# A change to a kernel

A Trainium2 kernel in raw Bass. Each change is traced through the code before it is run; then its result is given, and at the end why.

## The inputs

From the reference program:

~~~python
D_MODEL = 1024
BATCH = 1
SEQ = 1024
DEPTH = 1
DEC_BATCH = 1
DEC_SEQ = 64
PAST_LEN = 2048
CHUNK = 64
HEAD_DIM = 64
N_HEADS_A = 8
N_IDX_HEADS = 8
IDX_DIM = 64
TOPK_MAX = 256
N_HEADS_B = 8
N_KV_B = 2
GROUP_B = N_HEADS_B // N_KV_B
WINDOW = 128
WINDOW_CHUNKS = WINDOW // CHUNK
NUM_BUCKETS = 32
MAX_DISTANCE = 1024
D_FF = 4 * D_MODEL
EPS = 1e-6
Q_BLOCK = 128
NEG_INF = -1e30
WIDTH_A = N_HEADS_A * HEAD_DIM
WIDTH_B = N_HEADS_B * HEAD_DIM
SPLITS = (WIDTH_A, HEAD_DIM, HEAD_DIM, N_IDX_HEADS * IDX_DIM, IDX_DIM, N_IDX_HEADS,
          WIDTH_B, N_KV_B * HEAD_DIM, N_KV_B * HEAD_DIM, D_MODEL, D_MODEL)
IN_COLS = sum(SPLITS)
kernel_name = 'hybrid_stream_dsa_swa_step'
_drawn_inputs = setup_inputs
def setup_inputs(seed: int = 0) -> dict:
    key = jax.random.key(seed)
    ks = jax.random.split(key, 24)
    f32 = jnp.float32
    def nrm(k, shape, s):
        return jax.random.normal(k, shape, f32) * s
    w_c = min(WINDOW, PAST_LEN)
    return {
        'x_prompt': nrm(ks[0], (BATCH, SEQ, D_MODEL), 1.0),
        'x_sample': nrm(ks[1], (DEC_BATCH, DEC_SEQ, D_MODEL), 1.0),
        'cache_k_a': nrm(ks[2], (DEPTH, DEC_BATCH, PAST_LEN, HEAD_DIM), 1.0),
        'cache_v_a': nrm(ks[3], (DEPTH, DEC_BATCH, PAST_LEN, HEAD_DIM), 1.0),
        'cache_kidx': nrm(ks[4], (DEPTH, DEC_BATCH, PAST_LEN, IDX_DIM), 1.0),
        'cache_k_win': nrm(ks[5], (DEPTH, DEC_BATCH, w_c, N_KV_B, HEAD_DIM), 1.0),
        'cache_v_win': nrm(ks[6], (DEPTH, DEC_BATCH, w_c, N_KV_B, HEAD_DIM), 1.0),
        'c_prompt': nrm(ks[7], (BATCH, D_MODEL), 1.0),
        'c_sample': nrm(ks[8], (DEC_BATCH, D_MODEL), 1.0),
        'w_ada': nrm(ks[9], (DEPTH, D_MODEL, 6 * D_MODEL), 0.5 * D_MODEL ** -0.5),
        'b_ada': nrm(ks[10], (DEPTH, 6 * D_MODEL), 0.02),
        'g_norm1': 1.0 + nrm(ks[11], (DEPTH, D_MODEL), 0.05),
        'w_in': nrm(ks[12], (DEPTH, D_MODEL, IN_COLS), D_MODEL ** -0.5),
        'w_oa': nrm(ks[13], (DEPTH, WIDTH_A, D_MODEL), WIDTH_A ** -0.5),
        'w_ob': nrm(ks[14], (DEPTH, WIDTH_B, D_MODEL), WIDTH_B ** -0.5),
        'w_out': nrm(ks[15], (DEPTH, D_MODEL, D_MODEL), D_MODEL ** -0.5),
        'sinks': nrm(ks[16], (DEPTH, N_HEADS_B), 1.0),
        'rel_table': nrm(ks[17], (NUM_BUCKETS, N_HEADS_A + N_HEADS_B), 0.5),
        'g_norm2': 1.0 + nrm(ks[18], (DEPTH, D_MODEL), 0.05),
        'w_up': nrm(ks[19], (DEPTH, D_MODEL, D_FF), D_MODEL ** -0.5),
        'w_down': nrm(ks[20], (DEPTH, D_FF, D_MODEL), D_FF ** -0.5),
        'g_final': 1.0 + nrm(ks[21], (D_MODEL,), 0.05),
    }
def setup_inputs(seed=0):
    import zlib
    import numpy as np
    out = dict(_drawn_inputs(seed))
    spreads = {}
    factors = {'cache_k_a': 3.769,
     'cache_v_a': 3.176,
     'cache_kidx': 3.468,
     'sinks': 22.651,
     'rel_table': 4.677}
    for name, (base, spread) in spreads.items():
        noise = np.random.default_rng([zlib.crc32(name.encode()), seed]).standard_normal(out[name].shape)
        drawn = base * np.exp(spread * noise) if base else spread * noise
        out[name] = jnp.asarray(drawn.astype(out[name].dtype))
    for name, factor in factors.items():
        out[name] = (out[name] * factor).astype(out[name].dtype)
    return out
~~~

## The kernel

This version passes the check below. Parts that the changes do not touch are left out, as marked.

~~~python
from contextlib import ExitStack, contextmanager
import concourse.bass as bass
from concourse import mybir
F32 = mybir.dt.float32
F32R = mybir.dt.float32r
I32 = mybir.dt.int32
ALU = mybir.AluOpType
ACT = mybir.ActivationFunctionType
AX = mybir.AxisListType.X
P = 128
DM = 1024
SEQ = 1024
DEC = 64
PAST = 2048
CHUNK = 64
HD = 64
# ... lines 17 to 24 left out
TOK = SEQ + DEC
KT = DM // P
NT = 9
NBLK = SEQ // P
SKEYS = PAST + DEC
GROUPS = [(0, 364), (364, 362), (726, 362)]
ACTW = KT * TOK
REL0 = SKEYS
RELS = SKEYS + P
NBANK = 6
T_QA, T_KV, T_QI, T_KI, T_QB, T_KB, T_VB, T_GATE, NTILE = 0, 4, 5, 9, 10, 14, 15, 16, 32
SEL_BLOCKS = list(range(2, NBLK))
# ... lines 37 to 42 left out
SEL_W = _o + SKEYS
NSEL = len(SEL_BLOCKS) + 1
# ... lines 45 to 48 left out
SEL_BITS = 32
# ... lines 50 to 79 left out
        for pair in range(4):
# ... lines 81 to 110 left out
def hybrid_step(nc, x_prompt, x_sample, cache_k_a, cache_v_a, cache_kidx, cache_k_win, cache_v_win,
# ... lines 112 to 115 left out
    with ExitStack() as ctx:
        ARENA, ARENA_AT = 53200, 16512
        ctx.enter_context(nc.sbuf_tensor("arena", [P, ARENA], F32))
        def at(name, shape, dt, off):
            size = 1
            for s in shape[1:]:
                size *= s
            assert off + size <= ARENA, name
            return nc.alloc_sbuf_tensor_at(name, shape, dt, offset=ARENA_AT + 4 * off)
        A, B, C = 0, 2 * ACTW, 4 * ACTW
        W = 5 * ACTW
        S = W + 6 * 1024
# ... lines 128 to 138 left out
        ident = keep("ident", [P, P])
# ... lines 140 to 195 left out
        qI_hl = [at(f"qI_hl{s}", [P, 2 * QTOK], F32R, B + 9088 + 2 * QTOK * s) for s in range(2)]
        cacheI = at("cacheI", [P, 16, 2, HD], F32, B + 12416)
        relu_d = [at(f"relu_d{s}", [P, 1024], F32, B + 14464 + 1024 * s) for s in range(2)]
        score = at("score", [P, SEL_W], F32, C)
        selmask = at("selmask", [P, SEL_W], F32R, C)
        over = at("over", [P, SKEYS], F32, B)
        tie = at("tie", [P, SKEYS], F32, B + 2112)
        rank = at("rank", [P, SKEYS], F32, B + 4224)
# ... lines 204 to 267 stand in the diff
            return psum_w[rows, 512 * b:512 * b + n]
        zT = nc.dram_tensor("zT_scratch", (NTILE * P, TOK), F32, kind="Internal")
        xTd = nc.dram_tensor("xT_scratch", (DM, TOK), F32, kind="Internal")
        relF = nc.dram_tensor("rel_bias_scratch", (16, RELS), F32, kind="Internal")
        names = {}
        def sem(name):
            if name not in names:
                names[name] = ctx.enter_context(nc.semaphore(name))
            return names[name]
# ... lines 277 to 353 left out
        def _(sp):
            jobs = Count()
            raw_in = sem("raw_in0"), sem("raw_in1")
            def twice(dst, make_src, signal):
                for half in range(2):
                    sp.dma_start(dst(slice(64 * half, 64 * half + 64)), make_src(half)).then_inc(signal, 16)
            sp.dma_start(ident[:, :], ident_in).then_inc(sem("ident_in"), 16)
# ... lines 361 to 363 left out
            for src, r0, n in ((b_ada, 0, 48), (g_norm1, 48, 8), (g_norm2, 56, 8), (c_prompt, 64, 8), (c_sample, 72, 8)):
                sp.dma_start(vec_rows[r0:r0 + n, :], bass.AP(src.tensor, 0, [[P, n], [1, P]])).then_inc(sem("vec_in"), 16)
            sp.dma_start(sink_b[:, :], bass.AP(sinks.tensor, 0, [[0, P], [1, 8]])).then_inc(sem("sink_in"), 16)
            def load_ada(n, slot):
                sp.dma_start(ada_w[slot][:, :, :],
                             bass.AP(w_ada.tensor, n * 512, [[6 * DM, P], [P * 6 * DM, KT], [1, 512]]))\
                    .then_inc(sem(f"ada_in{slot}"), 16)
# ... lines 371 to 387 left out
            def load_w(slot, srcs):
                sp.wait_ge(sem("w_split"), jobs.next())
                for dst, src in srcs:
                    sp.dma_start(dst, src).then_inc(raw_in[slot], 16)
# ... lines 392 to 398 left out
            def project(t0, trips):
                with loop(sp, trips, {jobs: 2}) as i:
                    for u in range(2):
                        load_in(t0, u, i)
# ... lines 403 to 413 left out
            sp.wait_ge(sem("h_lo_done"), NT)
# ... lines 415 to 419 left out
            stored = sem("out_stored")
            rows = lambda ap: ap[0, 0].rearrange("(t p) d -> p t d", p=P)
            sp.wait_ge(sem("kidx_done"), 1)
            sp.dma_start(rows(kidx_p), kidx_tok[:, 0:NBLK, :]).then_inc(stored, 16)
            sp.dma_start(kidx_s[0, 0], kidx_tok[0:DEC, NBLK, :]).then_inc(stored, 16)
            load_tile(IDX_TILES[3], 1)
            project(0, 2)
# ... lines 427 to 486 stand in the diff
                sp.dma_start(kB_raw[r, :, :], bass.AP(zT, T_KB * P * TOK, [[TOK, HD], [HD * TOK, 2], [1, TOK]]))\
                    .then_inc(sem("kB_in"), 16)
            sp.dma_start(vwin[:, :], wide(cache_v_win)).then_inc(sem("vwin_in"), 16)
            sp.wait_ge(sem("y_done"), NA)
            for half in range(2):
                r = slice(64 * half, 64 * half + 64)
                sp.dma_start(biasBS[r, :, :], bass.AP(relF, (8 + half) * RELS + REL0 - P - (DEC - 1),
                                                      [[1, DEC], [2 * RELS, 4], [1, 3 * CHUNK]])).then_inc(sem("biasBS_in"), 16)
# ... lines 495 to 535 left out
            sp.dma_start(xT[:, :, :], bass.AP(xTd, 0, [[TOK, P], [P * TOK, KT], [1, TOK]])).then_inc(sem("xT_in"), 16)
# ... lines 537 to 546 left out
            sp.dma_start(g_fin[:, :], bass.AP(g_final.tensor, 0, [[0, P], [1, DM]])).then_inc(sem("gfin_in"), 16)
            for t in range(NT):
                sp.wait_ge(sem("y_ready"), t + 1)
                dst = y_prompt[0, t * P:t * P + P, :] if t < NBLK else y_sample[0, :, :]
                sp.dma_start(dst, y_out[t % 2][0:(P if t < NBLK else DEC), :]).then_inc(sem(f"y_stored{t % 2}"), 16)
            sp.wait_ge(sem("y_stored0"), 16 * 5)
            sp.wait_ge(sem("y_stored1"), 16 * 4)
            sp.wait_ge(sem("out_stored"), 16 * 12)
        @block.gpsimd
        def _(pl):
            jobs = Count()
            raw_in = [Count(), Count()]
            hi_made = Count()
            pl.sem_inc(sem("w_split"), 2)
            def split(slot, dmas=1):
                j = jobs.next()
                pl.wait_ge(sem(f"raw_in{slot}"), raw_in[slot].next(16 * dmas))
                pl.wait_ge(sem("w_used"), j)
                pl.sem_inc(sem("split_begun"), 1)
                pl.tensor_copy(w_hi[slot][:, :], w_raw[slot][:, :]).then_inc(sem("w_hi_made"), 1)
                pl.wait_ge(sem("w_hi_made"), hi_made.next())
                pl.tensor_tensor(w_lo[slot][:, :], w_raw[slot][:, :], w_hi[slot][:, :].bitcast(F32),
                                 ALU.subtract).then_inc(sem("w_split"), 1)
# ... lines 570 to 575 left out
            for t in range(NT):
                n = P if t < NBLK else DEC
                pl.wait_ge(sem("h_hi_done"), t + 1)
                pl.tensor_tensor(h_lo[:, :, t * P:t * P + n], h_f[t % 2][:, :, 0:n],
                                 h_hi[:, :, t * P:t * P + n].bitcast(F32), ALU.subtract).then_inc(sem("h_lo_done"), 1)
            for n in range(1, 6):
                split(n % 2)
# ... lines 583 to 588 stand in the diff
                pl.tensor_tensor(q[64:P, :], q_raw[64:P, ::-1], q[64:P, :].bitcast(F32), ALU.subtract)\
                    .then_inc(sem("q_split"), 1)
                pl.wait_ge(sem("q_split"), hh + 1)
                if hh % 2 == 1:
                    pair = hh // 2
                    if pair >= 2:
                        pl.wait_ge(sem("piece_made"), through(starts[pair - 1]))
                    for half in range(2):
                        pl.tensor_copy(q_pair[pair_slot(pair)][:, 64 * half:64 * half + 64],
                                       q_hl[q_slot(hh - 1 + half)][:, 0:DEC].bitcast(F32)).then_inc(sem("q_pair_done"), 1)
                    pl.wait_ge(sem("q_pair_done"), hh + 1)
# ... lines 600 to 602 left out
            for k in range(1, KT, 2):
                pl.wait_ge(sem("h2_hi_done"), k + 1)
# ... lines 605 to 610 left out
        def _(pe):
            uses = Count()
            jobs = Count()
# ... lines 614 to 627 left out
            def start_job():
                pe.wait_ge(sem("w_split"), 2 + jobs.next())
            per = {jobs: 2, uses: 6}
            def project(trips):
                with loop(pe, trips, dict(per)) as i:
                    for u in range(2):
                        start_job()
                        for g, (c0, n) in enumerate(GROUPS):
                            group_product(u, KT, range(KT), slice(0, P), h_hi, h_lo, range(KT), c0, n, 3 * u + g, first=(g == 0))
# ... lines 637 to 646 left out
            pe.transpose(bank(7, 80), vec_rows[:, :], ident[0:80, 0:80]).then_inc(sem("vec_turned"), 1)
            pe.wait_ge(sem("silu_done"), 1)
            def ada(n, in_count, slot):
                pe.wait_ge(sem(f"ada_in{slot}"), in_count)
# ... lines 651 to 675 left out
            for t in range(NT):
# ... lines 677 to 680 left out
                for k in range(KT):
                    ins = pe.transpose(bank(2 + 2 * (t % 2), 1024)[:, k * P:k * P + n],
                                       x_tok[t % XRING][0:n, k * P:k * P + P], ident[0:n, 0:n])
                ins.then_inc(sem("xn_turned"), 1)
                if t + AHEAD < NT:
# ... lines 686 to 707 stand in the diff
                ins = pe.transpose(bank(0, 1152, slice(0, n))[:, t * P:t * P + HD + 8], z_out[0:HD + 8, 0, t * P:t * P + n],
                                   ident[0:HD + 8, 0:HD + 8])
            ins.then_inc(sem("kidx_turned"), 1)
            def beside_step(pr, step):
                g, k = divmod(step, KT)
                c0, m = GROUPS[g]
                slot = pr % 2
# ... lines 715 to 733 left out
            for n, (grp, h, _, c0, w) in enumerate(pieces):
# ... lines 735 to 743 left out
                for cc in range(0, w, 512):
                    wc = min(512, w - cc)
                    out = bank(2 * (n % 2) + cc // 512, wc)
                    for p in range(2):
# ... lines 748 to 751 left out
                        else:
                            keys = (kI_hi, kI_lo)[p][:, SEQ:TOK]
# ... lines 754 to 756 left out
                    beside_step(pr, step)
            pe.wait_ge(sem("relu_done"), NPIECE)
# ... lines 759 to 782 stand in the diff
                    pe.wait_ge(sem("q_pair_done"), 2 * (pair + 1))
                    queries = [q_pair[pair_slot(pair)][:, :]]
                else:
                    q0 = TOK - P - P * u["blk"]
                    hh = [8 * (u["br"] == "b") + h for h in u["heads"]]
                    pe.wait_ge(sem("q_split"), hh[-1] + 1)
                    queries = [q_hl[q_slot(h)][:, q0:q0 + P] for h in hh]
# ... lines 790 to 823 left out
            def values(u, kb):
                own = u["w"] - P * kb < P
                if u["br"] == "a":
                    tok = kv_tok[:, kb if u["blk"] is not None else NBLK, HD:P]
# ... lines 828 to 850 left out
            def turn_outputs(pair, part):
                pe.wait_ge(sem("y_done"), starts[pair + 1])
# ... lines 853 to 859 left out
            def ada_chunk(j):
                pe.wait_ge(sem(f"ada_c_in{j % 3}"), 16 * (j // 3 + 1))
                for k in range(KT):
                    ins = pe.matmul(ada_bank(j)[:, 256 + 2 * j:258 + 2 * j], ada_c[j % 3][:, k, :], siluT[:, k::KT],
                                    start=(k == 0), stop=(k == KT - 1))
                ins.then_inc(sem("ada_used"), 1)
            def weigh_all(u):
# ... lines 867 to 878 stand in the diff
                n = u["n"]
                pe.wait_ge(sem("probs_made"), n + 1)
                for g, _, tiles in u["groups"][:2]:
# ... lines 882 to 887 stand in the diff
                    weigh_all(u)
                for pair, part in turned_after(n):
                    turn_outputs(pair, part)
                if n + 1 == NA:
                    pe.wait_ge(sem("kwin_in"), 32)
                    pe.wait_ge(sem("piece_biased"), through(NA))
                    for g in range(2):
                        ins = pe.transpose(bank(0)[:, g * P:g * P + P], kwin_d[:, g, :, :].rearrange("p a d -> p (a d)"), ident[:, :])
# ... lines 896 to 961 left out
        def _(ac):
# ... lines 963 to 970 left out
            ac.dma_start(relF.ap(), bias_rows[:, :]).then_inc(sem("rel_stored"), 16)
# ... lines 972 to 1006 left out
            def z_tile(u, before, dst, select=False):
                ac.wait_ge(sem(f"z_stored{u}"), before)
                for g, (c0, n) in enumerate(GROUPS):
                    ac.wait_ge(sem("acc_full"), uses.next() + 1)
                    ac.activation(z_out[:, u, c0:c0 + n], bank(3 * u + g, n), ACT.Copy).then_inc(sem("bank_free"), 1)
                    if select and g != 1:
                        count_signs()
                ac.wait_ge(sem("bank_free"), uses.n + NBANK)
                ac.dma_start(dst, z_out[:, u, :]).then_inc(sem(f"z_stored{u}"), 16)
            def z_evacuate(t0, trips, select=False):
                with loop(ac, trips, {zs: 2, uses: 6, passes: 4 * select}) as i:
                    for u in range(2):
                        z_tile(u, zs.n * 8 + 16,
                               bass.AP(zT, i * (2 * P * TOK) + (t0 + u) * P * TOK, [[TOK, P], [1, TOK]]), select)
            def count_signs():
                ac.wait_ge(sem("thresh_ready"), passes.next())
# ... lines 1023 to 1026 left out
                ins.then_inc(sem("signs_counted"), 1)
            def keys_hi(dst, src, read, value, signal):
                ac.wait_ge(sem(read), value)
                ac.activation(dst, src, ACT.Copy, scale=HD ** -0.5).then_inc(sem(signal), 1)
            for g, (c0, n) in enumerate(GROUPS):
# ... lines 1032 to 1035 left out
                ac.activation(z_out[0:HD + 8, 0, c], bank(g, n, slice(0, HD + 8)), ACT.Copy).then_inc(sem("kI_hi_done"), 1)
# ... lines 1037 to 1056 left out
            for n, (grp, h, _, c0, w) in enumerate(pieces):
# ... lines 1058 to 1063 left out
                if n == LAST_SAMPLE + 2:
                    ac.wait_ge(sem("weighed"), LAST_SAMPLE + 1)
                    ac.activation(half_sum[0:DEC, :], score[DEC:P, SEL_SAMPLE:SEL_W], ACT.Copy).then_inc(sem("half_copied"), 1)
            for pr, g in beside_at.get(NPIECE, []):
                beside_out(pr, g)
            ac.wait_ge(sem("bank_free"), uses.n + NBANK)
            ac.dma_start(bass.AP(zT, T_KV * P * TOK, [[TOK, P], [1, TOK]]), z_out[:, 1, :]).then_inc(sem("z_stored1"), 16)
            zs.n = 2
# ... lines 1072 to 1086 stand in the diff
                    ac.wait_ge(sem("q_pair_done"), 2 * (hh // 2 - 1))
                    ac.wait_ge(sem("piece_made"), through(starts[hh // 2 - 1]))
                ac.activation(q_hl[q_slot(hh)][:, :], q_raw[:, ::-1], ACT.Copy).then_inc(sem("q_hi"), 1)
# ... lines 1090 to 1101 left out
            def copy_turned(g, before, n):
# ... lines 1103 to 1107 left out
                ac.activation(probT[1][:, 0:n], bank(5, n), ACT.Copy).then_inc(sem("turn_read1"), 1)
            def turn_hi(pair, part):
                br, m = divmod(pair, 4)
                if pair == 0 and part == 0:
                    ac.wait_ge(sem("out_stored"), 16 * 12)
                for g, tl in units[starts[pair + 1] - 1]["turn"][part:part + 1]:
                    c0, n = tl[0] * P, min(4 * P, TOK - tl[0] * P)
# ... lines 1115 to 1120 stand in the diff
            probs(units[1])
            for u in units:
                n = u["n"]
                for g, before, tiles in u["groups"][:2]:
# ... lines 1125 to 1130 stand in the diff
                    for half in range(2):
                        if n == starts[pair] + (3 if n < NA else 1) + 3 * half:
                            q_hi(2 * pair + 2 + half)
# ... lines 1134 to 1163 left out
            ac.activation(mid_rstd[0:DEC, NBLK:NT], mid_sq[0:DEC, NBLK:NT], ACT.Sqrt).then_inc(sem("sq_root"), 1)
            for k in range(KT):
# ... lines 1166 to 1173 left out
                ac.activation(h2_hi[:, k, :], h2_f[:, k % 2, :], ACT.Copy).then_inc(sem("h2_hi_done"), 1)
            us = Count()
            with loop(ac, 8, {us: 12}):
                for d in range(4):
                    for g, (c0, n) in enumerate(GROUPS):
                        s = (3 * d + g) % 2
                        ac.wait_ge(sem("u_relu_done"), us.next())
                        ac.activation(u_sq[:, s, 0:n], u_relu[:, s, 0:n], ACT.Square).then_inc(sem("u_squared"), 1)
                        ac.wait_ge(sem("u_squared"), us.n)
                        ac.activation(u_hi[:, d, c0:c0 + n], u_sq[:, s, 0:n], ACT.Copy).then_inc(sem("u_hi_done"), 1)
            def fin_square(t):
                n = P if t < NBLK else DEC
                ac.wait_ge(sem("fin_turned"), t + 1)
                ac.activation(y_sq[t % 2][0:n, :], bank(2 * (t % 4), 1024, slice(0, n)), ACT.Square,
                              accum_out=fin_sq[0:n, t:t + 1]).then_inc(sem("fin_squared"), 1)
            fin_square(0)
            for t in range(NT):
# ... lines 1191 to 1194 left out
                ac.activation(fin_rstd[0:n, t:t + 1], fin_sq[0:n, t:t + 1], ACT.Sqrt).then_inc(sem("fin_root"), 1)
        @block.vector
        def _(dv):
# ... lines 1198 to 1253 left out
            def keys_lo(dst, src, hi, made, value, signal):
                dv.wait_ge(sem(made), value)
                dv.scalar_tensor_tensor(dst, src, HD ** -0.5, hi.bitcast(F32), ALU.mult, ALU.subtract).then_inc(sem(signal), 1)
# ... lines 1257 to 1284 left out
            dv.tensor_copy(kidx_tok[0:DEC, NBLK, :], by_tile[0:DEC, NBLK, 0:HD]).then_inc(sem("w_tok_done"), 1)
# ... lines 1286 to 1317 left out
            with loop(dv, SEL_BITS, {chain: 5, passes: 1}):
                link(dv.tensor_scalar(cand[:, :], key_bits[:, :], bit[:, 0:1], None, ALU.bitwise_or))
                decode(thresh[:, :], cand[:, :]).then_inc(sem("thresh_ready"), 1)
                dv.wait_ge(sem("thresh_ready"), passes.next())
# ... lines 1322 to 1325 left out
                dv.wait_ge(sem("signs_counted"), passes.n)
# ... lines 1327 to 1357 left out
            for g in range(NSEL):
# ... lines 1359 to 1361 left out
                if g:
                    dv.wait_ge(sem("selected"), g)
# ... lines 1364 to 1366 left out
                link(dv.tensor_tensor_scan(rank[r, 0:w], tie[r, 0:w], tie[r, 0:w], 0.0, ALU.add, ALU.max))
                link(dv.scalar_tensor_tensor(tie[r, 0:w], rank[r, 0:w], need[r, g:g + 1], tie[r, 0:w], ALU.is_le, ALU.mult))
# ... lines 1369 to 1382 stand in the diff
                if u["br"] == "b":
                    dv.tensor_tensor(den[:, s, L], rsum[:, s, L], esink[:, s, L], ALU.add).then_inc(sem("den_made"), 1)
# ... lines 1385 to 1402 left out
                        dv.wait_ge(sem(f"biasA_in{h % 2}"), 16 * (u["pair"] + 1))
# ... lines 1404 to 1435 left out
            def copy_turned(g, before, n):
# ... lines 1437 to 1441 left out
                dv.tensor_copy(probT[0][:, 0:n], bank(4, n)).then_inc(sem("turn_read0"), 1)
            def turn_lo(pair, part):
                br, m = divmod(pair, 4)
                for g, tl in units[starts[pair + 1] - 1]["turn"][part:part + 1]:
                    c0, n = tl[0] * P, min(4 * P, TOK - tl[0] * P)
                    dv.wait_ge(sem("turn_hi"), 3 * pair + part + 1)
                    dv.tensor_tensor(blocks(y_lo[br][:, m, c0:c0 + n], n), forward(bank(4 + g % 2, n), n),
                                     blocks(y_hi[br][:, m, c0:c0 + n].bitcast(F32), n), ALU.subtract).then_inc(sem(f"turn_read{g % 2}"), 1)
            def normalised(u):
# ... lines 1451 to 1468 left out
                ins.then_inc(sem("y_done"), 1)
            biased(units[0])
            biased(units[1])
            for u in units:
# ... lines 1473 to 1475 left out
                denominator(u)
                if ahead(n):
# ... lines 1478 to 1483 stand in the diff
                    normalised(u if n < NA else units[n - 1])
                for pair, part in turned_after(n):
                    turn_lo(pair, part)
                if n + 1 == NA:
                    keys_lo(kB_lo[:, :, :], kB_raw[:, :, :], kB_hi[:, :, :], "kB_hi_done", 1, "kB_lo_done")
                    keys_lo(kBS_lo[:, :, :].rearrange("p g k -> p (g k)"), bank(0, 2 * P),
                            kBS_hi[:, :, :].rearrange("p g k -> p (g k)"), "kB_hi_done", 2, "kB_lo_done")
                    dv.wait_ge(sem("biasB_in"), 16)
# ... lines 1492 to 1538 left out
            dv.memset(sq_sum[:, :], 0.0).then_inc(sem("sq_added"), 2)
            squares = Count()
            with loop(dv, 4, {uses: 6, squares: 2}) as i:
                for u in range(2):
# ... lines 1543 to 1547 left out
                    dv.tensor_tensor(sq_sum[:, :], sq_sum[:, :], sq_tmp[:, u, :], ALU.add).then_inc(sem("sq_added"), 1)
# ... lines 1549 to 1556 left out
            dv.reciprocal(mid_rstd[0:DEC, NBLK:NT], mid_rstd[0:DEC, NBLK:NT]).then_inc(sem("mid_rstd_made"), 1)
# ... lines 1558 to 1562 left out
            for k in range(KT):
# ... lines 1564 to 1566 left out
                dv.tensor_tensor(h2_n[:, k % 2, :], xT[:, k, :], bank(5, TOK), ALU.mult).then_inc(sem("h2_scaled"), 1)
# ... lines 1568 to 1625 left out
~~~

## The check

Each version is built for the chip and then run in the instruction-level simulator with its race detector on. The run must end, and the outputs must be finite and agree with the reference within bounds. A version can fail by a data race, a semaphore race, a deadlock, NaN or inf, wrong values, a read of memory that it has not written, or a refusal by the build. The simulator fills memory that was never written with NaN and refuses most reads of bytes that still belong to an earlier tile.

## Change 1, to the kernel above

~~~diff
--- before.py
+++ after.py
@@ -204,64 +204,64 @@
         half_sum = at("half_sum", [P, SKEYS], F32, B + 6336)
         count_dump = at("count_dump", [P, SEL_W], F32, B)
         sign_dump = [at(f"sign_dump{s}", [P, SKEYS], F32, B + 12480 - s * SKEYS) for s in range(2)]
-        kA_hi = at("kA_hi", [P, TOK], F32R, A)
-        kA_lo = at("kA_lo", [P, TOK], F32R, A + 1088)
-        kv_tok = at("kv_tok", [P, NT, P], F32, A + 2176)
-        vb_tok = at("vb_tok", [P, NT, P], F32, A + 3328)
-        cacheV = at("cacheV", [P, 16, HD], F32, A + 4480)
-        biasA = [at(f"biasA{s}", [P, SEQ], F32, A + 5504 + 1024 * s) for s in range(2)]
-        q_raw = at("q_raw", [P, TOK], F32, A + 7552)
-        q_hl = [at(f"q_hl{s}", [P, TOK], F32R, (A + 8640, A + 9728, W + 3264, W + 4352, A + 4480, A + 5568)[s])
+        kA_hi = at("kA_hi", [P, TOK], F32R, B)
+        kA_lo = at("kA_lo", [P, TOK], F32R, B + 1088)
+        kv_tok = at("kv_tok", [P, NT, P], F32, B + 2176)
+        vb_tok = at("vb_tok", [P, NT, P], F32, B + 3328)
+        cacheV = at("cacheV", [P, 16, HD], F32, B + 4480)
+        biasA = [at(f"biasA{s}", [P, SEQ], F32, B + 5504 + 1024 * s) for s in range(2)]
+        q_raw = at("q_raw", [P, TOK], F32, B + 7552)
+        q_hl = [at(f"q_hl{s}", [P, TOK], F32R, (B + 8640, B + 9728, W + 3264, W + 4352, B + 4480, B + 5568)[s])
                 for s in range(6)]
-        q_pair = [at(f"q_pair{s}", [P, P], F32R, (A + 10816, W + 5440, A + 6656)[s]) for s in range(3)]
-        logit = [at(f"logit{s}", [P, 1024], F32, A + 10944 + 1024 * s) for s in range(3)]
-        logit_b = [at(f"logit_b{s}", [P, 512], F32, A + 10944 + 512 * s) for s in range(4)]
+        q_pair = [at(f"q_pair{s}", [P, P], F32R, (B + 10816, W + 5440, B + 6656)[s]) for s in range(3)]
+        logit = [at(f"logit{s}", [P, 1024], F32, B + 10944 + 1024 * s) for s in range(3)]
+        logit_b = [at(f"logit_b{s}", [P, 512], F32, B + 10944 + 512 * s) for s in range(4)]
         logit_s = at("logit_s", [P, SKEYS], F32, W)
-        logit_w = at("logit_w", [P, 3 * CHUNK], F32, A + 6784)
-        probT = [at(f"probT{s}", [P, 4 * P], F32, A + 15168 + 512 * s) for s in range(2)]
-        y_tok = [at(f"y_tok{s}", [P, NT, P], F32, (A + 16192, W + 2112, A + 1152)[s]) for s in range(3)]
-        y_hi = [at(f"y{b}_hi", [P, 4, TOK], F32R, B + ACTW * n) for n, b in enumerate("AB")]
-        y_lo = [at(f"y{b}_lo", [P, 4, TOK], F32R, B + ACTW * n + 4352) for n, b in enumerate("AB")]
-        kAS_hi = at("kAS_hi", [P, PAST], F32R, B + ACTW)
-        kAS_lo = at("kAS_lo", [P, PAST], F32R, B + ACTW + 2048)
-        biasS = at("biasS", [P, SKEYS], F32, B + ACTW + 4096)
-        tok_raw = [at(f"tok_raw{m}", [P, TOK], F32, (B + 7424, A + 9728, A + 10816)[m]) for m in range(3)]
-        kA_raw = at("kA_raw", [P, TOK], F32, B + 6336)
-        cacheA = at("cacheA", [P, 16, 2, HD], F32, B + 12416)
-        kb_tok = at("kb_tok", [P, NT, P], F32, B + 4288)
+        logit_w = at("logit_w", [P, 3 * CHUNK], F32, B + 6784)
+        probT = [at(f"probT{s}", [P, 4 * P], F32, B + 15168 + 512 * s) for s in range(2)]
+        y_tok = [at(f"y_tok{s}", [P, NT, P], F32, (B + 16192, W + 2112, B + 1152)[s]) for s in range(3)]
+        y_hi = [at(f"y{b}_hi", [P, 4, TOK], F32R, A + ACTW * n) for n, b in enumerate("AB")]
+        y_lo = [at(f"y{b}_lo", [P, 4, TOK], F32R, A + ACTW * n + 4352) for n, b in enumerate("AB")]
+        kAS_hi = at("kAS_hi", [P, PAST], F32R, A + ACTW)
+        kAS_lo = at("kAS_lo", [P, PAST], F32R, A + ACTW + 2048)
+        biasS = at("biasS", [P, SKEYS], F32, A + ACTW + 4096)
+        tok_raw = [at(f"tok_raw{m}", [P, (TOK, P + DEC, TOK)[m]], F32, B + (10944, 14208, 12032)[m]) for m in range(3)]
+        kA_raw = at("kA_raw", [P, TOK], F32, B + 13120)
+        cacheA = at("cacheA", [P, 16, 2, HD], F32, C + SEL_W)
+        kb_tok = at("kb_tok", [P, 2, P], F32, B + 14400)
         kB_hi = at("kB_hi", [P, 2, TOK], F32R, C)
         kB_lo = at("kB_lo", [P, 2, TOK], F32R, C + 2176)
         kBS_hi = at("kBS_hi", [P, 2, P], F32R, C + 4352)
         kBS_lo = at("kBS_lo", [P, 2, P], F32R, C + 4608)
         biasB = at("biasB", [P, 8, 2 * P], F32, C + SEL_W)
-        ada_c = [at(f"ada_c{s}", [P, KT, P], F32, A + (2304, 12992, 14016)[s]) for s in range(3)]
-        biasBS = at("biasBS", [P, 4, 3 * CHUNK], F32, A)
+        ada_c = [at(f"ada_c{s}", [P, KT, P], F32, B + (2304, 12992, 14016)[s]) for s in range(3)]
+        biasBS = at("biasBS", [P, 4, 3 * CHUNK], F32, B)
         vwin = at("vwin", [P, P], F32, C + SEL_W + 2048)
         kwin_d = at("kwin_d", [P, 2, 2, HD], F32, W + 5568)
-        kB_raw = at("kB_raw", [P, 2, TOK], F32, B + 15232)
-        m_hi = at("m_hi", [P, KT, TOK], F32R, A)
-        m_lo = at("m_lo", [P, KT, TOK], F32R, A + ACTW)
+        kB_raw = at("kB_raw", [P, 2, TOK], F32, A + 15232)
+        m_hi = at("m_hi", [P, KT, TOK], F32R, B)
+        m_lo = at("m_lo", [P, KT, TOK], F32R, B + ACTW)
         gate = [at(f"gate{s}", [P, 2, TOK], F32, C + 2 * TOK * s) for s in range(2)]
         mixA = [at(f"mixA{s}", [P, 364], F32, C + 4352 + 368 * s) for s in range(2)]
         mixB = [at(f"mixB{s}", [P, 364], F32, C + 5088 + 368 * s) for s in range(2)]
         mixS = [at(f"mixS{s}", [P, 364], F32, C + 5824 + 368 * s) for s in range(2)]
         xT = at("xT", [P, KT, TOK], F32, C)
-        h2_hi = at("h2_hi", [P, KT, TOK], F32R, B)
-        h2_lo = at("h2_lo", [P, KT, TOK], F32R, B + ACTW)
-        sq_sum = at("sq_sum", [P, TOK], F32, B + ACTW + 5 * TOK)
-        sq_tmp = at("sq_tmp", [P, 2, TOK], F32, B + ACTW + 6 * TOK)
-        h2_n = at("h2_n", [P, 2, TOK], F32, A + 4352)
-        h2_f = at("h2_f", [P, 2, TOK], F32, A + 6528)
-        ones = at("ones", [P, P], F32, A + 8704)
-        u_hi = at("u_hi", [P, 4, TOK], F32R, A)
-        u_lo = at("u_lo", [P, 4, TOK], F32R, A + 4352)
-        u_relu = at("u_relu", [P, 2, 368], F32, A + 8832)
-        u_sq = at("u_sq", [P, 2, 368], F32, A + 9568)
-        g_fin = at("g_fin", [P, DM], F32, A + 11016)
-        y_sq = [at(f"y_sq{s}", [P, DM], F32, A + (12040, 15144)[s]) for s in range(2)]
-        y_out = [at(f"y_out{s}", [P, DM], F32, A + 13064 + 1024 * s) for s in range(2)]
-        fin_sq = at("fin_sq", [P, NT], F32, A + 15112)
-        fin_rstd = at("fin_rstd", [P, NT], F32, A + 15128)
+        h2_hi = at("h2_hi", [P, KT, TOK], F32R, A)
+        h2_lo = at("h2_lo", [P, KT, TOK], F32R, A + ACTW)
+        sq_sum = at("sq_sum", [P, TOK], F32, A + ACTW + 5 * TOK)
+        sq_tmp = at("sq_tmp", [P, 2, TOK], F32, A + ACTW + 6 * TOK)
+        h2_n = at("h2_n", [P, 2, TOK], F32, B + 4352)
+        h2_f = at("h2_f", [P, 2, TOK], F32, B + 6528)
+        ones = at("ones", [P, P], F32, B + 8704)
+        u_hi = at("u_hi", [P, 4, TOK], F32R, B)
+        u_lo = at("u_lo", [P, 4, TOK], F32R, B + 4352)
+        u_relu = at("u_relu", [P, 2, 368], F32, B + 8832)
+        u_sq = at("u_sq", [P, 2, 368], F32, B + 9568)
+        g_fin = at("g_fin", [P, DM], F32, B + 11016)
+        y_sq = [at(f"y_sq{s}", [P, DM], F32, B + (12040, 15144)[s]) for s in range(2)]
+        y_out = [at(f"y_out{s}", [P, DM], F32, B + 13064 + 1024 * s) for s in range(2)]
+        fin_sq = at("fin_sq", [P, NT], F32, B + 15112)
+        fin_rstd = at("fin_rstd", [P, NT], F32, B + 15128)
         psum = ctx.enter_context(nc.psum_tensor("psum", [P, 8, 512], F32))
         psum_w = psum[:, :, :].rearrange("p b c -> p (b c)")
         def bank(b, n=512, rows=slice(0, P)):
@@ -427,60 +427,68 @@
             project(10, 3)
             def load_tok(m):
                 t = (T_KV, T_KB, T_VB)[m]
-                sp.dma_start(tok_raw[m][:, :], bass.AP(zT, t * P * TOK, [[TOK, P], [1, TOK]])).then_inc(sem(f"tok_in{m}"), 16)
-            sp.wait_ge(sem("thresh_ready"), 1)
-            sp.wait_ge(sem("z_stored1"), 32)
-            load_tok(0)
-            twice(lambda r: kA_raw[r, :], lambda half: bass.AP(zT, T_KV * P * TOK, [[TOK, HD], [1, TOK]]), sem("kA_in"))
-            project(T_GATE, 8)
-            sp.wait_ge(sem("signs_counted"), SEL_BITS)
-            for half in range(2):
-                sp.dma_start(cacheA[:, :, half, :], cache_k_a[0, 0].rearrange("(t p) d -> p t d", p=P))\
-                    .then_inc(sem("cacheA_in"), 16)
-            sp.dma_start(biasB[:, :, :], bass.AP(relF, 8 * RELS + REL0 - P - (P - 1), [[1, P], [RELS, 8], [1, 2 * P]]))\
-                .then_inc(sem("biasB_in"), 16)
-            for slot in range(2):
-                sp.wait_ge(sem(f"z_stored{slot}"), 16 * 15)
-            for m in range(1, 3):
-                load_tok(m)
-            sp.dma_start(cacheV[:, :, :], cache_v_a[0, 0].rearrange("(t p) d -> p t d", p=P)).then_inc(sem("cacheV_in"), 16)
+                t0 = SEQ - P if m == 1 else 0
+                sp.dma_start(tok_raw[m][:, :], bass.AP(zT, t * P * TOK + t0, [[TOK, P], [1, TOK - t0]]))\
+                    .then_inc(sem(f"tok_in{m}"), 16)
             def load_q(hh):
                 if hh:
                     sp.wait_ge(sem("q_split"), hh)
                 row = T_QA * P + hh * HD if hh < 8 else T_QB * P + (hh - 8) * HD
                 twice(lambda r: q_raw[r, :], lambda half: bass.AP(zT, row * TOK, [[TOK, HD], [1, TOK]]), sem("q_in"))
-            def load_bias(pair):
+            def load_bias_a(pair):
                 for half in range(2):
                     hh = 2 * pair + half
                     if pair:
                         sp.wait_ge(sem("biased"), starts[pair - 1] + (8, 12)[half])
                     sp.dma_start(biasA[half][:, :], bass.AP(relF, hh * RELS + REL0 - (SEQ - P) - (P - 1), [[1, P], [1, SEQ]]))\
                         .then_inc(sem(f"biasA_in{half}"), 16)
+            def load_bias_s(pair):
                 if pair:
                     sp.wait_ge(sem("biased"), starts[pair])
-                else:
-                    sp.wait_ge(sem("cacheA_turned"), 2)
                 twice(lambda r: biasS[r, :],
                       lambda half: bass.AP(relF, (2 * pair + half) * RELS + REL0 - PAST - (DEC - 1), [[1, DEC], [1, SKEYS]]),
                       sem("biasS_in"))
+            for half in range(2):
+                sp.dma_start(cacheA[:, :, half, :], cache_k_a[0, 0].rearrange("(t p) d -> p t d", p=P))\
+                    .then_inc(sem("cacheA_in"), 16)
+            project(T_GATE, 5)
+            sp.wait_ge(sem("signs_counted"), SEL_BITS)
+            for slot in range(2):
+                sp.wait_ge(sem(f"z_stored{slot}"), 16 * 7)
+            twice(lambda r: kA_raw[r, :], lambda half: bass.AP(zT, T_KV * P * TOK, [[TOK, HD], [1, TOK]]), sem("kA_in"))
+            for m in range(3):
+                load_tok(m)
+            project(T_GATE + 10, 2)
+            sp.wait_ge(sem("selected"), NSEL)
+            sp.wait_ge(sem("out_stored"), 32)
             load_q(0)
-            load_bias(0)
+            sp.dma_start(cacheV[:, :, :], cache_v_a[0, 0].rearrange("(t p) d -> p t d", p=P)).then_inc(sem("cacheV_in"), 16)
+            load_bias_a(0)
+            project(T_GATE + 14, 1)
             load_q(1)
-            sp.wait_ge(sem("tok_done"), 3)
+            for slot in range(2):
+                sp.wait_ge(sem(f"z_stored{slot}"), 16 * 15)
+            load_bias_s(0)
+            sp.wait_ge(sem("tok_done"), 4)
             wide = lambda ap: ap[0, 0].rearrange("t g d -> t (g d)")
             for dst_p, dst_s, tok, c0 in ((k_a_p, k_a_s, kv_tok, 0), (v_a_p, v_a_s, kv_tok, HD)):
                 sp.dma_start(rows(dst_p), tok[:, 0:NBLK, c0:c0 + HD]).then_inc(stored, 16)
                 sp.dma_start(dst_s[0, 0], tok[0:DEC, NBLK, c0:c0 + HD]).then_inc(stored, 16)
             for dst_p, dst_s, cache, tok in ((k_win_p, k_win_s, cache_k_win, kb_tok), (v_win_p, v_win_s, cache_v_win, vb_tok)):
-                sp.dma_start(wide(dst_p), tok[:, NBLK - 1, :]).then_inc(stored, 16)
-                sp.dma_start(wide(dst_s)[P - DEC:P, :], tok[0:DEC, NBLK, :]).then_inc(stored, 16)
+                t = 0 if tok is kb_tok else NBLK - 1
+                sp.dma_start(wide(dst_p), tok[:, t, :]).then_inc(stored, 16)
+                sp.dma_start(wide(dst_s)[P - DEC:P, :], tok[0:DEC, t + 1, :]).then_inc(stored, 16)
                 sp.dma_start(wide(dst_s)[0:P - DEC, :], wide(cache)[DEC:P, :]).then_inc(stored, 16)
+            sp.wait_ge(sem("cacheA_turned"), 4)
+            sp.dma_start(biasB[:, :, :], bass.AP(relF, 8 * RELS + REL0 - P - (P - 1), [[1, P], [RELS, 8], [1, 2 * P]]))\
+                .then_inc(sem("biasB_in"), 16)
             for pair in range(1, 5):
                 load_q(2 * pair)
                 load_q(2 * pair + 1)
                 if pair < 4:
-                    load_bias(pair)
-            sp.wait_ge(sem("kAS_lo_done"), 2)
+                    load_bias_a(pair)
+                    load_bias_s(pair)
+            sp.wait_ge(sem("kAS_lo_done"), 4)
             for half in range(2):
                 r = slice(64 * half, 64 * half + 64)
                 sp.dma_start(kwin_d[:, :, half, :], cache_k_win[0, 0]).then_inc(sem("kwin_in"), 16)
@@ -583,6 +591,7 @@
             splits(2, 2)
             splits(3, 2)
             splits(8, 2)
+            pl.wait_ge(sem("w_split"), 2 + jobs.n)
             for hh in range(16):
                 q = q_hl[q_slot(hh)]
                 pl.wait_ge(sem("q_hi"), hh + 1)
@@ -686,22 +695,24 @@
                     turn_x(t + AHEAD)
             pe.wait_ge(sem("xT_staged"), NT)
             pe.wait_ge(sem("mod_done"), 1)
-            def turn_cache(raw, m, signal):
+            def turn_cache(m):
                 for k in range(8):
                     ins = pe.transpose(bank(6, 1024)[:, k * P:k * P + P],
-                                       raw[:, 8 * m + k, :, :].rearrange("p a d -> p (a d)"), ident[:, :])
-                ins.then_inc(sem(signal), 1)
-            def project_tile(u):
+                                       cacheI[:, 8 * m + k, :, :].rearrange("p a d -> p (a d)"), ident[:, :])
+                ins.then_inc(sem("cacheI_turned"), 1)
+            def project_tile(u, between=None):
                 start_job()
                 for g, (c0, n) in enumerate(GROUPS):
                     pe.wait_ge(sem("h_lo_done"), -(-(c0 + n) // P))
                     group_product(u, KT, range(KT), slice(0, P), h_hi, h_lo, range(KT), c0, n, 3 * u + g, first=(g == 0))
+                    if between:
+                        between(g)
             project_tile(0)
             pe.wait_ge(sem("cacheI_in"), 32)
-            turn_cache(cacheI, 0, "cacheI_turned")
+            turn_cache(0)
             project_tile(1)
             pe.wait_ge(sem("kIS_lo_done"), 1)
-            turn_cache(cacheI, 1, "cacheI_turned")
+            turn_cache(1)
             pe.wait_ge(sem("bank_free"), NBANK + 3)
             for t in range(NT):
                 n = P if t < NBLK else DEC
@@ -759,24 +770,35 @@
             pe.wait_ge(sem("bank_free"), uses.n + NBANK)
             project(2)
             project(3)
-            project(8)
-            pe.wait_ge(sem("cacheA_in"), 32)
-            for m in range(2):
-                if m:
-                    pe.wait_ge(sem("kAS_lo_done"), 1)
-                turn_cache(cacheA, m, "cacheA_turned")
+            project(6)
+            def turn_tok(steps):
+                for c, m, t in steps:
+                    n = P if t < NBLK else DEC
+                    t0 = (t - (NBLK - 1 if m == 1 else 0)) * P
+                    ins = pe.transpose(bank(6, 1024, slice(0, n))[:, c:c + P], tok_raw[m][:, t0:t0 + n], ident[:, :])
+                ins.then_inc(sem("tok_turned"), 1)
+            def beside_last(q, g):
+                if (q, g) == (0, 0):
+                    pe.wait_ge(sem("tok_in0"), 16)
+                    turn_tok([(P * t, 0, t) for t in range(NBLK)])
+                elif (q, g) == (0, 1):
+                    pe.wait_ge(sem("tok_in1"), 16)
+                    pe.wait_ge(sem("tok_done"), 1)
+                    turn_tok([(0, 0, NBLK), (P, 1, NBLK - 1), (2 * P, 1, NBLK)])
+                elif (q, g) == (0, 2):
+                    pe.wait_ge(sem("tok_in2"), 16)
+                    pe.wait_ge(sem("tok_done"), 2)
+                    turn_tok([(P * t, 2, t) for t in range(NBLK)])
+                elif (q, g) == (1, 0):
+                    pe.wait_ge(sem("tok_done"), 3)
+                    turn_tok([(0, 2, NBLK)])
+            project_tile(0)
+            project_tile(1)
+            for q in range(2):
+                project_tile(q, between=lambda g, q=q: beside_last(q, g))
+            for name, v in (("tok_done", 4), ("kA_lo_done", 1), ("mask_ready", 1), ("cacheV_in", 16), ("cacheA_in", 32)):
+                pe.wait_ge(sem(name), v)
             pe.wait_ge(sem("bank_free"), uses.n + NBANK)
-            for m in range(3):
-                pe.wait_ge(sem(f"tok_in{m}"), 16)
-                if m >= 2:
-                    pe.wait_ge(sem("tok_done"), m - 1)
-                b0 = 3 * (m % 2)
-                for t in range(NT):
-                    n = P if t < NBLK else DEC
-                    ins = pe.transpose(bank(b0, 1152, slice(0, n))[:, t * P:t * P + P], tok_raw[m][:, t * P:t * P + n], ident[:, :])
-                ins.then_inc(sem("tok_turned"), 1)
-            for name, v in (("tok_done", 3), ("kA_lo_done", 1), ("kAS_lo_done", 2), ("mask_ready", 1), ("cacheV_in", 16)):
-                pe.wait_ge(sem(name), v)
             def logits(u):
                 pair = u["pair"] + 4 * (u["br"] == "b")
                 if u["blk"] is None:
@@ -867,12 +889,21 @@
                 groups = u["groups"]
                 if u["n"] >= 2:
                     pe.wait_ge(sem("y_done"), u["n"] - 1)
+                if 1 <= u["n"] <= 4:
+                    pe.wait_ge(sem("kAS_lo_done"), u["n"])
                 if 0 <= u["n"] - NA < NADA:
                     ada_chunk(u["n"] - NA)
                 for k, (g, before, tiles) in enumerate(groups):
                     weigh(u, g, before, tiles)
                     if k + 2 < len(groups):
                         turn_probs(u, groups[k + 2][0], groups[k + 2][2])
+            def turn_cacheA(r):
+                if r:
+                    pe.wait_ge(sem("y_done"), r)
+                for k in range(4):
+                    ins = pe.transpose(bank(6 + (r + 1) % 2)[:, k * P:k * P + P],
+                                       cacheA[:, 4 * r + k, :, :].rearrange("p a d -> p (a d)"), ident[:, :])
+                ins.then_inc(sem("cacheA_turned"), 1)
             logits(units[0])
             logits(units[1])
             for u in units:
@@ -882,6 +913,8 @@
                     turn_probs(u, g, tiles)
                 if ahead(n):
                     logits(ahead(n))
+                if n < 4:
+                    turn_cacheA(n)
                 if n > NA:
                     weigh_all(units[n - 1])
                 if n < NA:
@@ -1072,15 +1105,15 @@
             z_evacuate(0, 2, select=True)
             z_evacuate(10, 3, select=True)
             z_evacuate(16, 3, select=True)
-            z_evacuate(22, 5)
-            ac.wait_ge(sem("out_stored"), 32)
+            z_evacuate(22, 3)
+            def gate_tile(q):
+                z_tile(q % 2, 16 * (8 + q // 2 - 1), bass.AP(zT, (T_GATE + q) * P * TOK, [[TOK, P], [1, TOK]]))
+            gate_tile(12)
+            gate_tile(13)
             ac.wait_ge(sem("selected"), NSEL)
             keys_hi(kA_hi[:, :], kA_raw[:, :], "kA_in", 32, "kA_hi_done")
-            for m in range(2):
-                keys_hi(kAS_hi[:, 1024 * m:1024 * m + 1024], bank(6, 1024), "cacheA_turned", m + 1, "kAS_hi_done")
             ac.activation(selmask[DEC:P, SEL_SAMPLE:SEL_W], selmask[0:DEC, SEL_SAMPLE:SEL_W].bitcast(F32), ACT.Copy)\
                 .then_inc(sem("mask_ready"), 1)
-            ac.wait_ge(sem("tok_done"), 3)
             def q_hi(hh):
                 ac.wait_ge(sem("q_in"), 32 * (hh + 1))
                 if hh >= 4:
@@ -1115,6 +1148,8 @@
                     ac.wait_ge(sem(f"turned{g % 2}"), g // 2 + 1)
                     ac.activation(blocks(y_hi[br][:, m, c0:c0 + n], n), forward(bank(4 + g % 2, n), n), ACT.Copy).then_inc(sem("turn_hi"), 1)
             q_hi(0)
+            gate_tile(14)
+            gate_tile(15)
             q_hi(1)
             ac.wait_ge(sem("sink_ready"), 1)
             probs(units[0])
@@ -1125,6 +1160,8 @@
                     copy_turned(g, before, P * len(tiles))
                 if ahead(n):
                     probs(ahead(n))
+                if n < 4:
+                    keys_hi(kAS_hi[:, 512 * n:512 * n + 512], bank(6 + (n + 1) % 2), "cacheA_turned", n + 1, "kAS_hi_done")
                 for g, before, tiles in u["groups"][2:]:
                     copy_turned(g, before, P * len(tiles))
                 for pair in range(7):
@@ -1369,14 +1406,14 @@
                 dv.scalar_tensor_tensor(selmask[r, c], tie[r, 0:w], -1.0, over[r, 0:w], ALU.add, ALU.add)\
                     .then_inc(sem("selected"), 1)
             keys_lo(kA_lo[:, :], kA_raw[:, :], kA_hi[:, :], "kA_hi_done", 1, "kA_lo_done")
-            for m in range(2):
-                c = slice(1024 * m, 1024 * m + 1024)
-                keys_lo(kAS_lo[:, c], bank(6, 1024), kAS_hi[:, c], "kAS_hi_done", m + 1, "kAS_lo_done")
-            for m, dst in enumerate((kv_tok, kb_tok, vb_tok)):
+            for m, tok in ((0, kv_tok), (2, vb_tok)):
                 dv.wait_ge(sem("tok_turned"), m + 1)
-                b0 = 3 * (m % 2)
-                dv.tensor_copy(dst[:, 0:NBLK, :].rearrange("p t c -> p (t c)"), bank(b0, 1024))
-                dv.tensor_copy(dst[0:DEC, NBLK, :], bank(b0 + 2, P, slice(0, DEC))).then_inc(sem("tok_done"), 1)
+                dv.tensor_copy(tok[:, 0:NBLK, :].rearrange("p t c -> p (t c)"), bank(6, 1024)).then_inc(sem("tok_done"), 1)
+                dv.wait_ge(sem("tok_turned"), m + 2)
+                if m == 0:
+                    dv.tensor_copy(kb_tok[:, 0, :], bank(6)[:, P:2 * P])
+                    dv.tensor_copy(kb_tok[0:DEC, 1, :], bank(6, 512, slice(0, DEC))[:, 2 * P:3 * P])
+                dv.tensor_copy(tok[0:DEC, NBLK, :], bank(6, P, slice(0, DEC))).then_inc(sem("tok_done"), 1)
             def denominator(u):
                 s, L = ring(u), slice(0, u["lanes"])
                 dv.wait_ge(sem("probs_made"), u["n"] + 1)
@@ -1478,6 +1515,9 @@
                     biased(ahead(n), between=u)
                 else:
                     inverse(u)
+                if n < 4:
+                    c = slice(512 * n, 512 * n + 512)
+                    keys_lo(kAS_lo[:, c], bank(6 + (n + 1) % 2), kAS_hi[:, c], "kAS_hi_done", n + 1, "kAS_lo_done")
                 for g, before, tiles in u["groups"][2:]:
                     copy_turned(g, before, P * len(tiles))
                 if n != NA:
~~~

### Trace

1. The diff in order.
   - Buffers: the attention set moves from A to B. y_hi/y_lo, kAS, biasS, kB_raw and h2 move to A, and m_hi/m_lo and the FFN scratch move to B. tok_raw, kA_raw, kb_tok (now `[P, 2, P]`) and cacheA get new places.
   - SP: cacheA is loaded early. T_GATE is cut into 5+2+1 trips. There are new waits on z_stored, selected and out_stored, load_bias is split, and biasB moves behind cacheA_turned 4.
   - Pool: one wait on w_split.
   - PE: `project(6)` plus four project_tile calls. Token transposes go beside the last two, in banks 6-7. cacheA is turned in four quarters inside units 0-3.
   - ACT: gate_tile 12-15, and keys_hi in quarters. DVE: a new token copy order, and keys_lo in quarters.

2. Offsets. ACTW = 8704, so A=0, B=17408, C=34816, W=43520. The six blocks of SEL_W should hold 128·(3+…+8)=4224 columns, plus 2112 gives 6336, if each block has its full causal width. cacheA then takes C+6336..8384, below C's end at 8704. In B: tok_raw0 10944..12032, tok_raw2 12032..13120, kA_raw 13120..14208, tok_raw1 14208..14400, kb_tok 14400..14656, probT from 15168, y_tok0 16192..17344. These fit, and tok_raw, kA_raw and kb_tok are disjoint from each other.

3. Do token loads land on live sign_dump (10368..14592)? SP first executes `sp.wait_ge(sem("signs_counted"), SEL_BITS)`. The select trips give (2+3+3)·4=32 passes, equal to SEL_BITS, so the last sign write precedes these DMAs.

4. Are the KV, KB and VB tiles in DRAM by then? The final wait of 16·15 with 13 trips of projection means each slot starts at 16·2. Tiles 0-3 and 10-15 take five trips, giving 16·7, exactly what SP waits for. Each store waits for the previous one's full count, so no partial count can satisfy it. `gate_tile(12)` asks 16·(8+6-1)=16·13: 2+5+6=13. `gate_tile(14)` asks 16·14, and the final load waits for 16·15. All agree.

5. Tile counts. SP loads 10+4+2 gate tiles; Pool makes 16 with `splits(8, 2)`; PE does 12+2+2; ACT evacuates 6+6+2+2. Banks 3*u+g alternate correctly, since 28 and 30 use u=0 and 29 and 31 use u=1.

6. Can the wait on selected close a cycle? SP withholds tiles 30 and 31 until selected NSEL. DVE's selection needs threshold passes, which need ACT through tile 21, whose weights SP loaded before blocking on signs_counted. Loading tile 25 needs split 23, which needs PE through tile 21; that is available. ACT drains 28 and 29 before its own wait on selected, and SP has loaded both. Then q_in comes from `load_q(0)`, issued before tiles 30-31. Pool reaches its q loop after split 31, which needs w_used only through 29. `load_q(1)` waits q_split 1, which comes from Pool after q_hi(0). No cycle.

7. Token transposes by hand. PE (0,0): tok_in0, eight tiles into banks 6-7, tok_turned 1. DVE copies and gives tok_done 1. PE (0,1) waits 1, writes columns 0, 128 and 256 of bank 6, tok_turned 2. DVE for m=0 waits 0+2, reads kb from 128:256 and 256:384 and kv's tail from 0:128; tok_done 2. PE (0,2) waits 2, tok_turned 3. DVE m=2 waits 3, tok_done 3. PE (1,0) waits 3, turns the tail, tok_turned 4, tok_done 4. For m=1, t0 is 0 for t=7 and 128 for t=8, with n=64, within 192 columns. Every matmul-side write to bank 6 follows the read it would meet; the projections use banks 0-5, so the Trainium skill's PSUM collision rule (two engines in one bank and quadrant) is not touched.

8. Are kb_tok's uncounted copies visible to SP at tok_done 4? They precede the counted copies on VectorE, which the Trainium skill describes as a strict FIFO engine queue, and two later tok_done increments come after a PE round trip.

9. Does B get overwritten while selection still reads it? kA_hi (0..1088) is written by ACT after selected NSEL. kv_tok over tie and rank is written by DVE itself, after the tok_turned round trip. cacheV, biasA and q_raw (over half_sum) are loaded after SP's wait on selected. The ACT wait on out_stored 32 is gone; SP's identical wait stands before load_q(0), and ACT's q_hi(0) follows q_in. ACT's kA_hi at B now precedes it only through selected; count_dump and `over` used those bytes already. kidx_tok's offset is left out, so this rests on those earlier writes.

10. Does A receive anything before h is dead? h_hi/h_lo's placement is left out; the new layout suggests A. biasS is loaded after z_stored 16·15, which implies every product was evacuated. kAS_hi is written after cacheA_turned, which PE signals after its last product. y comes later still. Logits overwrite tok_raw and kA_raw only after PE passes tok_done 4 and kA_lo_done 1.

11. Quarters of cacheA, bank 6+(r+1)%2: r=0 bank 7, r=1 bank 6, r=2 bank 7, r=3 bank 6. The weigh body is omitted; the waits imply accumulation in 6+n%2. r=1 waits y_done 1, so unit 0's result is read. weigh(1) waits kAS_lo_done 1, weigh(2) waits 2, up to weigh(4) with 4. Liveness: at n=3 PE waits y_done 3, from DVE finishing unit 2, which needs kAS_hi_done 3, ACT, and cacheA_turned 3, already given at PE n=2. ACT's q_hi(2) at n=3 comes after its keys_hi, so SP's cacheA_turned 4 wait is met before ACT needs load_q(2).

12. PE no longer waits for kAS before logits. Who needs kAS? Only the sample unit. The biasA waits at +8 and +12, and load_bias_s waiting for `starts[pair]`, place it last in its pair, at about n=12. PE issues its logits two units ahead, after the wait for kAS_lo_done 4 at n=4. The index covers 4·512=2048 keys. biasB replaces cacheA only after cacheA_turned 4.

13. ada_c[2] (14016..15040) now covers kb_tok. Its load lines are left out. kb_tok's stores must land before ACT's turn_hi passes out_stored 16·12, and the ada chunks start at NA, many units later; an order through that chain is likely but unseen. cacheA's early load at C+SEL_W has its earlier tenants unseen too: SP issues it after the load of tile 15, whose w_split wait puts PE past the score pieces.

14. Weighing. No fault is found in the printed lines; counts, banks and waits match. The riskiest new access is cacheA's transposes into banks 6 and 7 beside the weighing, closed by `pe.wait_ge(sem("kAS_lo_done"), u["n"])` together with `pe.wait_ge(sem("y_done"), r)`. Remaining doubt is a data race with an unseen tenant, at kb_tok/ada_c or C+SEL_W. The forecast is a pass.

Verdict before the run: it passes the check (chance of passing: 82 in 100).

### Result

The version passed the check. It also gave the right result on a Trainium2 chip.

## Why change 1 passed

A near version failed with a data race:

~~~text
RaceCondition: Serialization hazard (Pool instruction with Q7 core 4 reading SBUF partitions 64-79 then Pool instruction with Q7 core 0 reading SBUF partitions 64-79): the earlier instruction is Pool instruction #78 and engine Pool is only synchronized with Pool instructions through #77 when the current instruction issues; two Q7 cores both reading, or both writing, the same 16 SBUF partitions at the same time can corrupt data and hang the Pool engine (seen on trn2 hardware). Make the Pool engine wait for the earlier instruction's completion before it issues the current one.
Earlier instruction:
[cut]
~~~

From that version to this one:

~~~diff
--- before.py
+++ after.py
@@ -592,4 +592,5 @@
             splits(3, 2)
             splits(8, 2)
+            pl.wait_ge(sem("w_split"), 2 + jobs.n)
             for hh in range(16):
                 q = q_hl[q_slot(hh)]
~~~

The most fragile place is Pool's passage from weight splitting to the `q[64:P, :]` subtraction. Each split ends with a subtract into `w_lo`, starting at partition 0, so partitions 64-79 belong to Q7 core 4. The q subtraction starts at partition 64, so its core 0 reads 64-79. The message states the rule: two cores reading the same 16 partitions at once can corrupt data and hang Pool, so Pool must wait for the earlier instruction's completion.

The old kernel had that order indirectly. `z_evacuate(22, 5)` preceded `q_hi(0)`, ACT waited for PE's last tile, and PE had waited for the last `w_split`; Pool's `q_hi` wait inherited it. The change puts `q_hi(0)` before `gate_tile(14)` and `gate_tile(15)`, so that wait no longer covers the last two splits.

The near version lacks only `pl.wait_ge(sem("w_split"), 2 + jobs.n)`. Its message says Pool is synchronized through #77, likely the final `w_hi` copy awaited through `w_hi_made`, and not with #78, likely the final `w_lo` subtract. `w_split` starts at 2 and gains one per split, so the added wait needs every subtract finished. No deadlock follows: SP loads tiles 30 and 31 before `load_q(1)`.

The trace in hindsight. No step decided it: the Pool wait appears only in step 1, and step 6 passes "Pool reaches its q loop after split 31" without asking whether that subtract had finished. The forecast rested on other checks, of which the semaphore counts and the bank 6-7 turns hold on recount. Step 9 is false in "kv_tok over tie and rank": `kv_tok` is B+2176..3328, inside `tie` (2112..4224); `rank` begins at 4224, and it is `vb_tok` (3328..4480) that reaches both. Step 8 leans on queue order together with the later counted copies. Steps 9, 10 and 13 rest partly on left-out lines, and step 12's "about n=12" is a guess. The pass settles, for this check, the doubts over `kb_tok` under `ada_c` and over C+SEL_W.

To carry over. When a change moves a consumer earlier on another engine, recheck which completions its semaphore still implies. On Pool, compare neighbouring instructions with different start partitions, since different Q7 cores may touch the same 16 partitions.
